# A change to a kernel

A Trainium2 kernel in Tile for eight cores. Each change is traced through the code before it is run; then its result is given, and at the end why.

## The inputs

From the reference program:

~~~python
D_MODEL = 1024
BATCH = 1
SEQ = 256
DEPTH = 4
N_MIXERS = 3
SB_HEADS = 16
SB_HEAD_DIM = D_MODEL // SB_HEADS
SB_BLOCK = 128
SSD_EXPAND = 2
SSD_D_INNER = SSD_EXPAND * D_MODEL
SSD_HEAD_DIM = 64
SSD_HEADS = SSD_D_INNER // SSD_HEAD_DIM
SSD_GROUPS = 8
SSD_HPG = SSD_HEADS // SSD_GROUPS
SSD_STATE = 128
SSD_CONV = 4
SSD_CHUNK = 128
SSD_CONV_DIM = SSD_D_INNER + 2 * SSD_GROUPS * SSD_STATE
SSD_IN_DIM = SSD_D_INNER + SSD_CONV_DIM + SSD_HEADS
SSD_NORM_GROUP = SSD_D_INNER // SSD_GROUPS
SC_WIDTH = 3
D_FF = 2816
RMS_EPS = 1e-6
N_SB_LAYERS = (DEPTH + 2) // 3
N_SSD_LAYERS = (DEPTH + 1) // 3
N_SC_LAYERS = DEPTH // 3
kernel_name = "hybrid_sb_ssd_shortconv_macaron"
_drawn_inputs = setup_float32
def setup_float32(seed: int = 0) -> dict:
    key = jax.random.key(0)
    ks = jax.random.split(key, 24)
    f32 = jnp.float32
    def wn(k, shape, fan_in):
        return jax.random.normal(k, shape, f32) * (fan_in ** -0.5)
    def gain(k, shape):
        return 1.0 + 0.01 * jax.random.normal(k, shape, f32)
    dt0 = jnp.exp(jax.random.uniform(ks[14], (N_SSD_LAYERS, SSD_HEADS), f32)
                  * (np.log(0.1) - np.log(0.001)) + np.log(0.001))
    dt_bias = dt0 + jnp.log(-jnp.expm1(-dt0))
    return {
        "x": jax.random.normal(ks[0], (BATCH, SEQ, D_MODEL), f32),
        "ffn1_norm": gain(ks[1], (DEPTH, D_MODEL)),
        "ffn1_w_gu": wn(ks[2], (DEPTH, D_MODEL, 2 * D_FF), D_MODEL),
        "ffn1_w_down": wn(ks[3], (DEPTH, D_FF, D_MODEL), D_FF),
        "mix_norm": gain(ks[4], (DEPTH, D_MODEL)),
        "ffn2_norm": gain(ks[5], (DEPTH, D_MODEL)),
        "ffn2_w_gu": wn(ks[6], (DEPTH, D_MODEL, 2 * D_FF), D_MODEL),
        "ffn2_w_down": wn(ks[7], (DEPTH, D_FF, D_MODEL), D_FF),
        "sb_w_qkv": wn(ks[8], (N_SB_LAYERS, D_MODEL, 3 * D_MODEL), D_MODEL),
        "sb_w_o": wn(ks[9], (N_SB_LAYERS, D_MODEL, D_MODEL), D_MODEL),
        "ssd_w_in": wn(ks[10], (N_SSD_LAYERS, D_MODEL, SSD_IN_DIM), D_MODEL),
        "ssd_conv_w": wn(ks[11], (N_SSD_LAYERS, SSD_CONV, SSD_CONV_DIM), SSD_CONV),
        "ssd_conv_b": 0.01 * jax.random.normal(ks[12], (N_SSD_LAYERS, SSD_CONV_DIM), f32),
        "ssd_dt_bias": dt_bias,
        "ssd_a_log": jnp.log(jax.random.uniform(ks[15], (N_SSD_LAYERS, SSD_HEADS), f32, 1.0, 16.0)),
        "ssd_d": gain(ks[16], (N_SSD_LAYERS, SSD_HEADS)),
        "ssd_norm": gain(ks[17], (N_SSD_LAYERS, SSD_D_INNER)),
        "ssd_w_out": wn(ks[18], (N_SSD_LAYERS, SSD_D_INNER, D_MODEL), SSD_D_INNER),
        "sc_w_in": wn(ks[19], (N_SC_LAYERS, D_MODEL, 3 * D_MODEL), D_MODEL),
        "sc_conv_w": wn(ks[20], (N_SC_LAYERS, SC_WIDTH, D_MODEL), SC_WIDTH),
        "sc_w_out": wn(ks[21], (N_SC_LAYERS, D_MODEL, D_MODEL), D_MODEL),
        "final_norm": gain(ks[22], (D_MODEL,)),
    }
def setup_float32(seed=0):
    import zlib
    import numpy as np
    out = dict(_drawn_inputs(seed))
    spreads = {}
    factors = {'ffn1_norm': 5.483,
     'mix_norm': 2.973,
     'ffn2_norm': 7.427,
     'ssd_conv_b': 26.811,
     'ssd_d': 64.0,
     'ssd_norm': 56.256,
     'final_norm': 31.819}
    for name, (base, spread) in spreads.items():
        noise = np.random.default_rng([zlib.crc32(name.encode()), seed]).standard_normal(out[name].shape)
        drawn = base * np.exp(spread * noise) if base else spread * noise
        out[name] = __import__('jax').numpy.asarray(drawn.astype(out[name].dtype))
    for name, factor in factors.items():
        out[name] = (out[name] * factor).astype(out[name].dtype)
    return out
def setup_inputs():
    return {k: jnp.asarray(v).astype(jnp.bfloat16) for k, v in setup_float32(0).items()}
~~~

## The kernel

This version passes the check below.

~~~python
import numpy as np
import ml_dtypes
import concourse.bass as bass
from concourse import mybir
ACT = mybir.ActivationFunctionType
OP = mybir.AluOpType
BF = mybir.dt.bfloat16
F32 = mybir.dt.float32
SH8 = ("core_a", "core_b", "hbm")
GROUPS = [list(range(8))]
EPS = 1e-6
NEG = -1.0e30
NSUB = 12
SILU, LNEXP = "silu_and_others", "natural_log_exp_and_others"
DEPTH = 4
def input_shard_spec():
    return {
        "ffn1_w_down": (None, SH8, None),
        "ffn2_w_down": (None, SH8, None),
        "sb_w_o": (None, SH8, None),
        "ssd_w_out": (None, SH8, None),
        "sc_w_out": (None, SH8, None),
    }
class Kern:
    def __init__(self, tc, ins, outs, stack):
        self.tc, self.nc, self.ins, self.out = tc, tc.nc, ins, outs[0]
        ent = stack.enter_context
        self.cst = ent(tc.tile_pool(name="cst", bufs=1))
        self.wp = ent(tc.tile_pool(name="wts", bufs=4))
        self.w1 = ent(tc.tile_pool(name="wts1", bufs=1))
        self.act = ent(tc.tile_pool(name="act", bufs=2))
        self.ps = ent(tc.tile_pool(name="psg", bufs=4, space=bass.MemoryType.PSUM))
        self.psd = ent(tc.tile_pool(name="psd", bufs=2, space=bass.MemoryType.PSUM))
        self.pss = ent(tc.tile_pool(name="pss", bufs=2, space=bass.MemoryType.PSUM))
        self.pid = self.nc.sync.partition_id()
        self.bulk = []
        self.hooks = {}
        self.idle = []
    def defer(self, name, fn):
        self.hooks.setdefault(name, []).append(fn)
    def hook(self, name):
        for fn in self.hooks.pop(name, []):
            fn()
    def load(self, out, in_):
        d = self.nc.sync.dma_start(out, in_)
        if len(self.bulk) >= DEPTH + 6:
            self.tc.add_manual_dep(
                d.ins,
                self.bulk[-DEPTH].ins.name,
                mybir.DependencyInfo(mybir.DependencyClass.Sync, mybir.DependencyReason.DATA),
                reason="few loads ahead of an exchange",
            )
        self.bulk.append(d)
    def const(self, name, arr, dt, eng=None):
        np_dt = ml_dtypes.bfloat16 if dt == BF else np.float32
        table = self.nc.inline_tensor(np.ascontiguousarray(arr.astype(np_dt)), name=name + "_tab")
        t = self.cst.tile(list(arr.shape), dt, name=name)
        (eng or self.nc.sync).dma_start(t[:], table[:])
        return t
    def bank(self, name):
        return self.ps.tile([128, 512], F32, name=name, tag="gu")
    def small(self, name):
        return self.pss.tile([128, 512], F32, name=name, tag="ss")
    def setup(self):
        nc, cst, ins, pid = self.nc, self.cst, self.ins, self.pid
        self.table(SILU)
        x = ins["x"]
        self.xtm = cst.tile([128, 2, 1024], BF, name="xtm")
        xown = cst.tile([128, 2, 128], BF, name="xown")
        grow = cst.tile([13, 128], BF, name="grow")
        grow0 = cst.tile([8, 128], BF, name="grow0")
        nc.scalar.dma_start(self.xtm[:, 0, :], x[0, 0:128, :])
        self.ident = self.const("ident", np.eye(128), BF, nc.scalar)
        self.identf = cst.tile([128, 128], F32, name="identf")
        nc.gpsimd.tensor_copy(self.identf[:], self.ident[:])
        nc.scalar.dma_start(grow0[:], ins["ffn1_norm"][0].rearrange("(k p) -> k p", p=128))
        w0 = self.load_ffn(1, 0)
        nc.scalar.dma_start(self.xtm[:, 1, :], x[0, 128:256, :])
        for n, key in enumerate(("ffn1_norm", "mix_norm", "ffn2_norm")):
            nc.sync.dma_start(grow[n * 4 : n * 4 + 4, :], ins[key][:, bass.ds(pid * 128, 128)])
        nc.sync.dma_start(grow[12:13, :], ins["final_norm"][bass.ds(pid * 128, 128)].unsqueeze(0))
        nc.sync.dma_start(
            xown[:], x[0].rearrange("(h t) f -> t h f", h=2)[:, :, bass.ds(pid * 128, 128)]
        )
        self.mhalf = cst.tile([128, 1], F32, name="mhalf")
        nc.vector.memset(self.mhalf[:], -0.5)
        self.ones_c = cst.tile([128, 1], BF, name="ones_c")
        nc.vector.memset(self.ones_c[:], 1.0 / 1024.0)
        self.ones_8 = cst.tile([8, 1], F32, name="ones_8")
        nc.vector.memset(self.ones_8[:], 1.0)
        self.ones_f = cst.tile([128, 128], F32, name="ones_f")
        nc.gpsimd.memset(self.ones_f[:], 1.0)
        self.ones_n = cst.tile([128, 128], BF, name="ones_n")
        nc.gpsimd.memset(self.ones_n[:], 1.0 / 256.0)
        self.ones_r = cst.tile([1, 128], BF, name="ones_r")
        nc.gpsimd.memset(self.ones_r[:], 1.0)
        self.eps = cst.tile([128, 1], F32, name="eps")
        nc.vector.memset(self.eps[:], EPS)
        self.ones_8f = cst.tile([8, 128], F32, name="ones_8f")
        nc.vector.memset(self.ones_8f[:], 1.0)
        self.q2 = [cst.tile([128, 2, 128], BF, name=f"q2_{h}") for h in range(2)]
        for h in range(2):
            nc.gpsimd.memset(self.q2[h][:], 0.0)
        self.raw = cst.tile([128, 4, 259], BF, name="raw")
        nc.gpsimd.memset(self.raw[:, :, 0:3], 0.0)
        self.chb = cst.tile([128, 258], F32, name="chb")
        nc.gpsimd.memset(self.chb[:, 0:2], 0.0)
        self.xg, self.recv, self.ssall = self.shared
        self.msg = [cst.tile([128, 8, 128], BF, name=f"msg{h}") for h in range(2)]
        self.xag = [cst.tile([128, 128], BF, name=f"xag{h}") for h in range(2)]
        self.ssrow = [cst.tile([1, 128], F32, name=f"ssrow{h}") for h in range(2)]
        self.xres = [cst.tile([128, 128], F32, name=f"xres{h}") for h in range(2)]
        self.xresg = [cst.tile([128, 128], F32, name=f"xresg{h}") for h in range(2)]
        self.ms0 = [None, None]
        p = self.pss.tile([128, 8], BF, name="pt_g0", tag="ss")
        nc.tensor.transpose(p[:], grow0[:], self.ident[0:8, 0:8])
        self.gain0 = cst.tile([128, 8], F32, name="gain0")
        nc.vector.tensor_copy(self.gain0[:], p[:])
        self.first_x(0)
        def own():
            p = self.pss.tile([128, 13], BF, name="pt_g", tag="ss")
            nc.tensor.transpose(p[:], grow[:], self.ident[0:13, 0:13])
            self.gown = cst.tile([128, 13], F32, name="gown")
            nc.vector.tensor_copy(self.gown[:], p[:])
            p = self.pss.tile([128, 2, 128], BF, name="pt_o", tag="ss")
            for h in range(2):
                nc.tensor.transpose(p[:, h, :], xown[:, h, :], self.ident[:])
            for h in range(2):
                nc.scalar.copy(self.xres[h][:], p[:, h, :])
                nc.vector.tensor_scalar(self.xresg[h][:], p[:, h, :], self.gcol(1), None, OP.mult)
        self.defer("G", lambda: (self.first_x(1), self.defer("G", own)))
        return w0
    def first_x(self, h):
        nc = self.nc
        p = self.ps.tile([128, 8, 128], BF, name="pt_x", tag="gu")
        for k in range(8):
            nc.tensor.transpose(p[:, k, :], self.xtm[:, h, k * 128 : (k + 1) * 128], self.ident[:])
        nc.vector.tensor_tensor(
            self.xg[h][:, 0:4, :], p[:, 0:4, :], self.gain0[:, 0:4].unsqueeze(2).to_broadcast([128, 4, 128]), OP.mult
        )
        nc.vector.tensor_tensor(
            self.xg[h][:, 4:8, :], p[:, 4:8, :], self.gain0[:, 4:8].unsqueeze(2).to_broadcast([128, 4, 128]), OP.mult
        )
        junk = self.act.tile([128, 1024], BF, name="junk", tag="junk", bufs=1)
        ms = self.act.tile([128, 1], F32, name="ms0", tag="ms0")
        nc.scalar.activation(junk[:], self.xtm[:, h, :], ACT.Square, accum_out=ms[:])
        self.ms0[h] = ms
    def gcol(self, s):
        col = 12 if s == NSUB else (s % 3) * 4 + s // 3
        return self.gown[:, col : col + 1]
    def load_late(self):
        nc, cst, ins, pid = self.nc, self.cst, self.ins, self.pid
        i = np.arange(128)
        self.ntri = self.const("ntri", -(i[:, None] > i[None, :]).astype(np.float32), BF)
        self.nones = self.const("nones", -np.ones((128, 128)), BF)
        neg = np.where(i[:, None] < i[None, :], 0.0, NEG)
        self.aneg = self.const("aneg", np.stack([neg] * 2, 1), BF)
    def load_ssd_params(self):
        nc, cst, ins, pid = self.nc, self.cst, self.ins, self.pid
        i = np.arange(128)
        self.triu = self.const("triu", (i[:, None] <= i[None, :]).astype(np.float32), F32)
        neg = np.where(i[:, None] <= i[None, :], 0.0, NEG)
        self.sneg = self.const("sneg", np.stack([neg] * 4, 1), BF)
        self.brow = cst.tile([1, 4, 128], BF, name="brow")
        r = self.srows = cst.tile([25, 128], BF, name="srows")
        cw = ins["ssd_conv_w"][0]
        cb = ins["ssd_conv_b"]
        nc.sync.dma_start(r[0:8, :], cw[:, bass.ds(pid * 256, 256)].rearrange("k (c p) -> k c p", c=2))
        nc.sync.dma_start(r[8:12, :], cw[:, bass.ds(2048 + pid * 128, 128)])
        nc.sync.dma_start(r[12:16, :], cw[:, bass.ds(3072 + pid * 128, 128)])
        nc.sync.dma_start(r[16:18, :], cb[0, bass.ds(pid * 256, 256)].rearrange("(c p) -> c p", c=2))
        nc.sync.dma_start(self.brow[:, 0:2, :], cb[:, bass.ds(pid * 256, 256)].rearrange("o (c p) -> o c p", c=2))
        nc.sync.dma_start(self.brow[:, 2, :], cb[:, bass.ds(2048 + pid * 128, 128)])
        nc.sync.dma_start(self.brow[:, 3, :], cb[:, bass.ds(3072 + pid * 128, 128)])
        nc.sync.dma_start(r[18:19, :], cb[:, bass.ds(2048 + pid * 128, 128)])
        nc.sync.dma_start(r[19:20, :], cb[:, bass.ds(3072 + pid * 128, 128)])
        nc.sync.dma_start(r[20:22, :], ins["ssd_norm"][0, bass.ds(pid * 256, 256)].rearrange("(c p) -> c p", c=2))
        nc.sync.dma_start(r[22:25, :], ins["sc_conv_w"][0, :, bass.ds(pid * 128, 128)])
        hr = self.hrow = cst.tile([1, 12], BF, name="hrow")
        for n, key in enumerate(("ssd_dt_bias", "ssd_a_log", "ssd_d")):
            nc.sync.dma_start(hr[:, n * 4 : n * 4 + 4], ins[key][:, bass.ds(pid * 4, 4)])
    def prep_ssd(self):
        nc, cst = self.nc, self.cst
        p = self.pss.tile([128, 25], BF, name="pt_s", tag="ss")
        nc.tensor.transpose(p[:], self.srows[:], self.ident[0:25, 0:25])
        self.sp = cst.tile([128, 25], F32, name="sparam")
        nc.vector.tensor_copy(self.sp[:], p[:])
        p = self.small("pt_h")
        nc.tensor.matmul(p[:, 0:12], self.ones_r[:], self.hrow[:], start=True, stop=True)
        self.hp = cst.tile([128, 12], F32, name="hparam")
        nc.vector.tensor_copy(self.hp[:], p[:, 0:12])
        self.nega = cst.tile([128, 4], F32, name="nega")
        nc.scalar.activation(self.nega[:], self.hp[:, 4:8], ACT.Exp)
        nc.vector.tensor_scalar(self.nega[:], self.nega[:], -1.0, None, OP.mult)
        self.dch = cst.tile([128, 2], F32, name="dch")
        for c in range(2):
            for e in range(2):
                nc.vector.tensor_copy(
                    self.dch[e * 64 : e * 64 + 64, c : c + 1],
                    self.hp[e * 64 : e * 64 + 64, 8 + 2 * c + e : 9 + 2 * c + e],
                )
        self.diag = cst.tile([128, 4, 4, 128], BF, name="diag")
        def one(c, k):
            col = (k * 2 + c) if c < 2 else (8 + (c - 2) * 4 + k)
            nc.gpsimd.tensor_scalar(
                self.diag[:, c, k, :], self.ident[:], self.sp[:, col : col + 1], None, OP.mult
            )
        self.dskip = cst.tile([128, 2, 128], BF, name="dskip")
        for c in range(2):
            nc.vector.tensor_scalar(self.dskip[:, c, :], self.ident[:], self.dch[:, c : c + 1], None, OP.mult)
        self.idle += [lambda c=c, k=k: one(c, k) for c in range(4) for k in range(4)]
    def load_ffn(self, which, layer):
        pid = self.pid
        gu = self.wp.tile([128, 8, 704], BF, name="wgu", tag="wgu")
        wd = self.wp.tile([128, 3, 1024], BF, name="wd", tag="wd")
        src = self.ins[f"ffn{which}_w_gu"][layer].rearrange("(k p) f -> p k f", p=128)
        for a in range(2):
            for kk in range(4):
                ks = slice(kk * 2, kk * 2 + 2)
                self.load(gu[:, ks, a * 352 : a * 352 + 352], src[:, ks, bass.ds(a * 2816 + pid * 352, 352)])
        sd = self.ins[f"ffn{which}_w_down"][layer]
        for m, n in ((0, 128), (1, 128), (2, 96)):
            self.load(wd[0:n, m, :], sd[m * 128 : m * 128 + n, :])
        return gu, wd
    def load_3(self, key, j, out_key):
        pid = self.pid
        w = self.w1.tile([128, 8, 384], BF, name="w3", tag="w3")
        src = self.ins[key][j].rearrange("(k p) f -> p k f", p=128)
        for n in range(3):
            for kk in range(2):
                ks = slice(kk * 4, kk * 4 + 4)
                self.load(w[:, ks, n * 128 : n * 128 + 128], src[:, ks, bass.ds(n * 1024 + pid * 128, 128)])
        wo = self.w1.tile([128, 1024], BF, name="wo", tag="wo")
        self.load(wo[:], self.ins[out_key][j])
        return w, wo
    def load_ssd(self):
        pid = self.pid
        w = self.w1.tile([128, 8, 772], BF, name="wssd")
        src = self.ins["ssd_w_in"][0].rearrange("(k p) f -> p k f", p=128)
        for dst, off, n in ((256, 2048, 256), (512, 4096, 128), (640, 5120, 128), (0, 0, 256)):
            for kk in range(2):
                ks = slice(kk * 4, kk * 4 + 4)
                self.load(w[:, ks, dst : dst + n], src[:, ks, bass.ds(off + pid * n, n)])
        self.load(w[:, :, 768:772], src[:, :, bass.ds(6144 + pid * 4, 4)])
        wo = self.w1.tile([128, 2, 1024], BF, name="wso")
        so = self.ins["ssd_w_out"][0].rearrange("(k p) f -> p k f", p=128)
        for k in range(2):
            self.load(wo[:, k, :], so[:, k, :])
        return w, wo
    def load_sub(self, s):
        layer, part = divmod(s, 3)
        if part != 1:
            return self.load_ffn(1 if part == 0 else 2, layer)
        if layer % 3 == 0:
            return self.load_3("sb_w_qkv", layer // 3, "sb_w_o")
        if layer % 3 == 1:
            return self.load_ssd()
        return self.load_3("sc_w_in", 0, "sc_w_out")
    def next_sem(self):
        s = self.cc.sems[self.sem_i]
        self.sem_i += 1
        return s
    def r_tok(self, h, p):
        nc = self.nc
        b = self.act.tile([128, 1], F32, name="rsq", tag="rsq")
        if self.ms0[h] is not None:
            nc.vector.tensor_scalar(b[:], self.ms0[h][:], 1.0 / 1024.0, EPS, OP.mult, OP.add)
            self.ms0[h] = None
        else:
            nc.tensor.matmul(p[:, 256:257], self.ssall[h][:], self.ones_8[:], start=True, stop=True)
            nc.vector.tensor_scalar(b[:], p[:, 256:257], EPS, None, OP.add)
        r = self.act.tile([128, 1], F32, name="rtok", tag="rtok", bufs=4)
        nc.gpsimd.tensor_tensor(r[:], b[:], self.mhalf[:], OP.pow)
        return r
    def r_both(self, h, p):
        nc = self.nc
        nc.tensor.matmul(p[:, 0:128], self.ones_8f[:], self.ssall[h][:], start=True, stop=True)
        nc.tensor.matmul(p[:, 128:129], self.ssall[h][:], self.ones_8[:], start=True, stop=True)
        return self.rsqrt(p[:, 0:129], 129, "rboth")
    def rsqrt(self, ms, n, tag):
        nc = self.nc
        r = self.act.tile([128, n], F32, name="rs", tag=tag)
        nc.scalar.activation(r[:], ms, ACT.Ln, bias=self.eps[:])
        nc.scalar.activation(r[:], r[:], ACT.Exp, scale=-0.5)
        return r
    def out_proj(self, h, s, parts, scale):
        nc = self.nc
        pd = [self.psd.tile([128, 4, 128], F32, name="pd", tag="pd") for _ in range(2)]
        n = len(parts)
        for i, (lhs, rhs, pre) in enumerate(parts):
            if pre is not None:
                pre()
            for f in range(8):
                nc.tensor.matmul(
                    pd[f // 4][:, f % 4, :],
                    lhs(f),
                    rhs,
                    start=i == 0 and f % 4 == 0,
                    stop=i == n - 1,
                    skip_group_check=True,
                )
        msg = self.msg[h]
        for b in range(2):
            nc.scalar.activation(msg[:, 4 * b : 4 * b + 2, :], pd[b][:, 0:2, :], ACT.Copy, scale=scale)
            nc.vector.tensor_scalar(msg[:, 4 * b + 2 : 4 * b + 4, :], pd[b][:, 2:4, :], scale, None, OP.mult)
        self.hook("S3")
        self.broadcast(self.recv[h], self.msg[h], rearrange="R p S f -> S p R f")
        keep = {}
        self.defer("S1", lambda: self.owner_sum(h, s, keep))
        self.defer("S2", lambda: self.owner_stats(h, s, keep))
    def broadcast(self, dst, src, **pattern):
        sem = self.next_sem()
        n = self.cc.remote_dma_broadcast_einops(dst[:], src[:], remote_sem=sem, **pattern)
        self.cc.wait_inc(sem, n, acquire=[dst[:]])
    def owner_sum(self, h, s, keep):
        nc = self.nc
        p = keep["p"] = self.small("psum")
        for k in range(8):
            nc.tensor.matmul(p[:, 0:128], self.ident[:], self.recv[h][:, k, :], start=k == 0, stop=k == 7)
        nc.vector.scalar_tensor_tensor(
            self.xag[h][:], p[:, 0:128], self.gcol(s + 1), self.xresg[h][:], OP.mult, OP.add
        )
        self.broadcast(self.xg[h], self.xag[h], repeat="R p f -> S p R f")
        def rest():
            nc.vector.tensor_tensor(self.xres[h][:], p[:, 0:128], self.xres[h][:], OP.add)
            sq = keep["sq"] = self.act.tile([128, 128], BF, name="sq", tag="sq")
            nc.scalar.activation(sq[:], self.xres[h][:], ACT.Square)
        self.defer("S1b", rest)
    def owner_stats(self, h, s, keep):
        self.hook("S1b")
        nc, p = self.nc, keep["p"]
        nc.tensor.matmul(p[0:1, 128:256], self.ones_c[:], keep["sq"][:], start=True, stop=True)
        nc.scalar.copy(self.ssrow[h][:], p[0:1, 128:256])
        self.broadcast(self.ssall[h], self.ssrow[h], repeat="R p f -> S (R p) f")
        if s + 2 <= NSUB:
            self.defer(
                "S3",
                lambda: nc.scalar.activation(self.xresg[h][:], self.xres[h][:], ACT.Copy, scale=self.gcol(s + 2)),
            )
    def proj(self, out, w, lo, n, h):
        for k in range(8):
            self.nc.tensor.matmul(out, w[:, k, lo : lo + n], self.xg[h][:, k, :], start=k == 0, stop=k == 7)
    def proj_tok(self, out, w, lo, n, h, mid=None):
        for k in range(8):
            if k == 4 and mid is not None:
                mid()
            self.nc.tensor.matmul(out, self.xg[h][:, k, :], w[:, k, lo : lo + n], start=k == 0, stop=k == 7)
    def rb(self, r, n):
        return r[:, 0:128].unsqueeze(1).to_broadcast([128, n, 128])
    def table(self, name):
        self.nc.scalar.preload_act_table_set(name)
    def ffn(self, h, s, w):
        nc = self.nc
        gu, wd = w
        sizes = (128, 128, 96)
        pg = self.bank("pgate")
        pr = self.small("pr")
        rs = []
        self.proj_tok(pg[:, 0:352], gu, 0, 352, h, lambda: rs.append(self.r_tok(h, pr)))
        r = rs[0]
        self.hook("G")
        pt = self.pss.tile([128, 3, 128], BF, name="pth", tag="ss")
        hs, ht, pu = [], [], []
        for m in range(3):
            hs.append(self.act.tile([128, 128], BF, name="hs", tag=f"hs{m}"))
            ht.append(self.act.tile([128, 128], BF, name="ht", tag=f"ht{m}"))
        def up(m):
            pu.append(self.bank("pup"))
            self.proj_tok(pu[m][:, 0 : sizes[m]], gu, 352 + m * 128, sizes[m], h)
        def mul(m):
            n = sizes[m]
            nc.vector.scalar_tensor_tensor(
                hs[m][:, 0:n], pu[m][:, 0:n], r[:], sg[:, m * 128 : m * 128 + n], OP.mult, OP.mult
            )
        def tr(m):
            n = sizes[m]
            nc.tensor.transpose(pt[0:n, m, :], hs[m][:, 0:n], self.ident[:])
            nc.scalar.copy(ht[m][0:n, :], pt[0:n, m, :])
        sg = self.act.tile([128, 352], F32, name="sg", tag="sg")
        nc.scalar.activation(sg[:], pg[:, 0:352], ACT.Silu, scale=r[:])
        up(0)
        mul(0)
        up(1)
        mul(1)
        self.hook("S1")
        tr(0)
        self.hook("S1b")
        up(2)
        mul(2)
        tr(1)
        pre = (None, lambda: (self.hook("S2"), tr(2)), None)
        parts = [
            (lambda f, m=m, n=n: wd[0:n, m, f * 128 : f * 128 + 128], ht[m][0:n, :], pre[m])
            for m, n in enumerate(sizes)
        ]
        self.out_proj(h, s, parts, 0.5)
        for fn in self.idle[:4]:
            fn()
        self.idle = self.idle[4:]
    def softplus(self, out, z, shape, tag):
        nc = self.nc
        a = self.act.tile(shape, F32, name="spa", tag=tag + "a")
        nc.scalar.activation(a[:], z, ACT.Abs)
        nc.scalar.activation(a[:], a[:], ACT.Exp, scale=-1.0)
        nc.scalar.activation(out, a[:], ACT.Ln, bias=1.0)
    def attention(self, h, s, w, st):
        nc = self.nc
        wqkv, wo = w
        if h == 0:
            self.table(LNEXP)
        p = self.bank("pqkv")
        pr = self.small("pr")
        rs = []
        def stats():
            nc.tensor.matmul(pr[:, 0:1], self.ssall[h][:], self.ones_8[:], start=True, stop=True)
            rs.append(self.rsqrt(pr[:, 0:1], 1, "ratt"))
        self.proj_tok(p[:, 0:384], wqkv, 0, 384, h, stats)
        r = rs[0]
        qk = self.act.tile([128, 256], BF, name="qk", tag="qk")
        v = self.act.tile([128, 128], BF, name="v", tag="v")
        nc.scalar.activation(qk[:], p[:, 0:256], ACT.Copy, scale=r[:])
        nc.vector.tensor_scalar(v[:], p[:, 256:384], r[:], None, OP.mult)
        yield
        if h == 0:
            self.hook("S1")
        pt = self.pss.tile([128, 2, 128], BF, name="ptq", tag="ss")
        for a in range(2):
            nc.tensor.transpose(pt[:, a, :], qk[:, a * 128 : a * 128 + 128], self.ident[:])
        q = self.q2[h]
        kt = self.act.tile([128, 128], BF, name="kt", tag="kt")
        for e in range(2):
            es = slice(e * 64, e * 64 + 64)
            nc.vector.tensor_scalar(q[es, e, :], pt[es, 0, :], 0.125, None, OP.mult)
        nc.scalar.copy(kt[:], pt[:, 1, :])
        st["k"].append(kt)
        st["v"].append(v)
        nb = h + 1
        n = 2 * nb
        pz = self.bank("pz").rearrange("p (b t) -> p b t", b=4)
        for kb in range(nb):
            o = pz[:, 2 * kb : 2 * kb + 2, :]
            nc.tensor.matmul(o, st["k"][kb][:], q[:], start=True, stop=kb < h)
            if kb == h:
                nc.tensor.matmul(o, self.ident[:], self.aneg[:], start=False, stop=True)
        if h == 0:
            self.hook("S2")
        l1 = self.act.tile([128, 4, 128], F32, name="l1", tag="l1")
        self.softplus(l1[:, 0:n, :], pz[:, 0:n, :], [128, n, 128], f"sp{n}")
        sp = self.act.tile([128, 4, 128], BF, name="spl", tag="spl")
        nc.vector.scalar_tensor_tensor(sp[:, 0:n, :], pz[:, 0:n, :], 0.0, l1[:, 0:n, :], OP.max, OP.add)
        lb = self.act.tile([128, 4, 128], F32, name="lb", tag="lb")
        nc.vector.scalar_tensor_tensor(lb[:, 0:n, :], pz[:, 0:n, :], 0.0, l1[:, 0:n, :], OP.min, OP.subtract)
        yield
        if h == 1:
            self.hook("S1")
        ptl = self.bank("ptl").rearrange("p (b t) -> p b t", b=4)
        for e in range(2):
            for kb in range(nb):
                o = ptl[:, kb * 2 + e, :]
                nc.tensor.matmul(o, self.ntri[:], sp[:, kb * 2 + e, :], start=True, stop=kb == h)
                if kb < h:
                    nc.tensor.matmul(o, self.nones[:], sp[:, 2 + e, :], start=False, stop=True)
        arg = self.act.tile([128, 4, 128], F32, name="arg", tag="arg")
        nc.vector.tensor_tensor(arg[:, 0:n, :], lb[:, 0:n, :], ptl[:, 0:n, :], OP.add)
        att = self.act.tile([128, 4, 128], BF, name="att", tag="att")
        nc.scalar.activation(att[:, 0:n, :], arg[:, 0:n, :], ACT.Exp)
        if h == 1 and s == 1:
            self.prep_ssd()
        if h == 1:
            self.table(SILU)
        yield
        po = self.bank("po")
        for e in range(2):
            for kb in range(nb):
                nc.tensor.matmul(
                    po[e * 64 : e * 64 + 64, 0:128],
                    st["v"][kb][:, e * 64 : e * 64 + 64],
                    att[:, kb * 2 + e, :],
                    start=kb == 0,
                    stop=kb == nb - 1,
                )
        if h == 1:
            self.hook("S2")
        ot = self.act.tile([128, 128], BF, name="ot", tag="ot")
        nc.vector.tensor_copy(ot[:], po[:, 0:128])
        self.out_proj(h, s, [(lambda f: wo[:, f * 128 : f * 128 + 128], ot[:], None)], 1.0)
        yield
    ATT_ORDER = (0, 0, 0, 1, 0, 1, 1, 1)
    def silu(self, out, v, tmp):
        nc = self.nc
        nc.scalar.activation(tmp, v, ACT.Exp, scale=-1.0)
        nc.scalar.activation(tmp, tmp, ACT.Ln, bias=1.0)
        nc.scalar.activation(tmp, tmp, ACT.Exp, scale=-1.0)
        nc.vector.tensor_tensor(out, v, tmp, OP.mult)
    def ssd(self, h, s, w, st):
        nc = self.nc
        win, wo = w
        t0 = 128 * h
        if h == 0:
            self.table(LNEXP)
        px = self.bank("px").rearrange("p (c t) -> p c t", c=4)
        pr = self.small("pr")
        for k in range(8):
            nc.tensor.matmul(pr[:, 264:268], self.xg[h][:, k, :], win[:, k, 768:772], start=k == 0, stop=k == 7)
        for c in (2, 3):
            self.proj(px[:, c, :], win, 256 + c * 128, 128, h)
        r = self.r_both(h, pr)
        for c in (0, 1):
            self.proj(px[:, c, :], win, 256 + c * 128, 128, h)
        dtr = self.act.tile([128, 4], F32, name="dtr", tag="dtr")
        nc.vector.scalar_tensor_tensor(dtr[:], pr[:, 264:268], r[:, 128:129], self.hp[:, 0:4], OP.mult, OP.add)
        tb = slice(3 + t0, 131 + t0)
        nc.vector.tensor_tensor(self.raw[:, 2:4, tb], px[:, 2:4, :], self.rb(r, 2), OP.mult)
        dl = self.act.tile([128, 4], F32, name="dl", tag="dl")
        self.softplus(dl[:], dtr[:], [128, 4], "spd")
        dt = self.act.tile([128, 4], F32, name="dt", tag="dt")
        nc.vector.scalar_tensor_tensor(dt[:], dtr[:], 0.0, dl[:], OP.max, OP.add)
        dta = self.act.tile([128, 4], F32, name="dta", tag="dta")
        nc.vector.tensor_tensor(dta[:], dt[:], self.nega[:], OP.mult)
        nc.vector.tensor_tensor(self.raw[:, 0:2, tb], px[:, 0:2, :], self.rb(r, 2), OP.mult)
        yield
        pc = self.bank("pc").rearrange("p (c t) -> p c t", c=4)
        xc = self.act.tile([128, 4, 128], BF, name="xc", tag="xc")
        ex = self.act.tile([128, 4, 128], F32, name="ex", tag="ex")
        def conv(cs):
            for c in cs:
                for k in range(4):
                    nc.tensor.matmul(
                        pc[:, c, :],
                        self.diag[:, c, k, :],
                        self.raw[:, c, t0 + k : t0 + k + 128],
                        start=k == 0,
                        stop=False,
                    )
                nc.tensor.matmul(pc[:, c, :], self.brow[:, c, :], self.ones_r[:], start=False, stop=True)
        pal = self.bank("pal").rearrange("p (c t) -> p c t", c=4)
        if h == 0:
            self.hook("S1")
        conv((2, 3))
        nc.tensor.matmul(pr[:, 272:276], self.triu[:], dta[:], start=True, stop=True)
        nc.tensor.matmul(pr[:, 276:280], self.ones_f[:], dta[:], start=True, stop=True)
        if h == 0:
            nc.tensor.matmul(pal[:], self.ident[:], self.sneg[:], start=True, stop=False, skip_group_check=True)
        for i in range(4):
            nc.tensor.matmul(
                pal[:, i, :],
                dta[:, i : i + 1].to_broadcast([128, 128]),
                self.triu[:],
                start=h == 1 and i == 0,
                stop=h == 0,
                skip_group_check=True,
            )
        ac = self.act.tile([128, 8], F32, name="ac", tag="ac")
        nc.vector.tensor_scalar(ac[:], pr[:, 272:280], -1.0, None, OP.mult)
        self.silu(xc[:, 2:4, :], pc[:, 2:4, :], ex[:, 2:4, :])
        if h == 1:
            ea = self.act.tile([128, 4, 128], F32, name="ea", tag="ea", bufs=1)
            nc.scalar.activation(ea[:], pal[:], ACT.Exp)
        conv((0, 1))
        if h == 1:
            nc.tensor.matmul(pal[:], self.ident[:], self.sneg[:], start=False, stop=True, skip_group_check=True)
        dec = self.act.tile([128, 4, 128], F32, name="dec", tag="dec")
        for i in range(4):
            nc.scalar.activation(dec[:, i, :], pal[:, i, :], ACT.Exp, bias=ac[:, i : i + 1])
        if h == 0:
            te = self.act.tile([128, 4], F32, name="te", tag="te")
            nc.vector.tensor_tensor(te[:], ac[:, 0:4], ac[:, 4:8], OP.subtract)
            nc.scalar.activation(te[:], te[:], ACT.Exp)
        self.silu(xc[:, 0:2, :], pc[:, 0:2, :], ex[:, 0:2, :])
        pz = self.bank("pzs")[:, 0:256].rearrange("p (c t) -> p c t", c=2)
        for c in range(2):
            self.proj(pz[:, c, :], win, c * 128, 128, h)
        zs = self.act.tile([128, 2, 128], F32, name="zs", tag="zs")
        zg = self.act.tile([128, 2, 128], F32, name="zg", tag="zg")
        if h == 0:
            self.hook("S2")
        yield
        pcb = self.bank("pcb")
        nc.tensor.matmul(pcb[:, 0:128], xc[:, 2, :], xc[:, 3, :], start=True, stop=True)
        nt = 3 if h == 0 else 2
        ptx = self.ps.tile([128, 3, 128], BF, name="ptx", tag="gu")
        for c in range(nt):
            nc.tensor.transpose(ptx[:, c, :], xc[:, c, :], self.ident[:])
        wt = self.act.tile([128, 4, 128], BF, name="wt", tag="wt")
        for c in range(2):
            nc.vector.tensor_tensor(
                wt[:, 2 * c : 2 * c + 2, :],
                dec[:, 2 * c : 2 * c + 2, :],
                pcb[:, 0:128].unsqueeze(1).to_broadcast([128, 2, 128]),
                OP.mult,
            )
        xd = self.act.tile([128, 4, 64], BF, name="xd", tag="xd")
        nc.vector.tensor_tensor(
            xd[:],
            ptx[:, 0:2, :].rearrange("p c (e d) -> p (c e) d", e=2),
            dt[:].unsqueeze(2).to_broadcast([128, 4, 64]),
            OP.mult,
        )
        if h == 1:
            ce = self.act.tile([128, 4, 128], BF, name="ce", tag="ce", bufs=1)
            nc.vector.tensor_tensor(ce[:], ea[:], xc[:, 3, :].unsqueeze(1).to_broadcast([128, 4, 128]), OP.mult)
        nc.vector.tensor_tensor(zs[:], pz[:], self.rb(r, 2), OP.mult)
        self.silu(zg[:], zs[:], ex[:, 0:2, :])
        py = self.bank("py")[:, 0:256].rearrange("p (c t) -> p c t", c=2)
        for c in range(2):
            nc.tensor.matmul(py[:, c, :], self.dskip[:, c, :], xc[:, c, :], start=True, stop=False, skip_group_check=True)
            for e in range(2):
                i = 2 * c + e
                o = py[e * 64 : e * 64 + 64, c, :]
                nc.tensor.matmul(o, xd[:, i, :], wt[:, i, :], start=False, stop=h == 0, skip_group_check=True)
                if h == 1:
                    nc.tensor.matmul(
                        o, st["s"][:, i * 64 : i * 64 + 64], ce[:, i, :], start=False, stop=True, skip_group_check=True
                    )
        y = self.act.tile([128, 2, 128], F32, name="y", tag="y")
        nc.vector.tensor_tensor(y[:], py[:], zg[:], OP.mult)
        ysq = self.act.tile([128, 2, 128], BF, name="ysq", tag="ysq")
        nc.scalar.activation(ysq[:], y[:], ACT.Square)
        if h == 1:
            self.hook("S1")
        yield
        pn = self.small("pn")
        for c in range(2):
            nc.tensor.matmul(pn[:, 0:128], self.ones_n[:], ysq[:, c, :], start=c == 0, stop=c == 1)
        rn = self.rsqrt(pn[:, 0:128], 128, "rn")
        if h == 0:
            bt = self.act.tile([128, 128], BF, name="bt", tag="bt", bufs=1)
            nc.scalar.copy(bt[:], ptx[:, 2, :])
        else:
            self.table(SILU)
        yn = self.act.tile([128, 2, 128], BF, name="yn", tag="yn")
        for c in range(2):
            nc.vector.scalar_tensor_tensor(yn[:, c, :], y[:, c, :], self.sp[:, 20 + c : 21 + c], rn[:], OP.mult, OP.mult)
        if h == 1:
            self.hook("S2")
        parts = [(lambda f, c=c: wo[:, c, f * 128 : f * 128 + 128], yn[:, c, :], None) for c in range(2)]
        self.out_proj(h, s, parts, 1.0)
        if h == 0:
            xte = self.act.tile([128, 4, 64], BF, name="xte", tag="xte", bufs=1)
            nc.vector.tensor_tensor(xte[:], xd[:], te[:].unsqueeze(2).to_broadcast([128, 4, 64]), OP.mult)
            pst = self.bank("pst")
            nc.tensor.matmul(pst[:, 0:256], bt[:], xte[:].rearrange("p a b -> p (a b)"), start=True, stop=True)
            st["s"] = self.act.tile([128, 256], BF, name="state", tag="state", bufs=1)
            nc.scalar.copy(st["s"][:], pst[:, 0:256])
        yield
    SSD_ORDER = (0, 0, 0, 1, 0, 1, 1, 1)
    def shortconv(self, h, s, w, st):
        nc = self.nc
        win, wo = w
        if h == 0:
            self.table(LNEXP)
        p = self.bank("psc")[:, 0:384].rearrange("p (c t) -> p c t", c=3)
        for c in range(3):
            self.proj(p[:, c, :], win, c * 128, 128, h)
        pr = self.small("pr")
        r = self.r_both(h, pr)
        self.hook("S1")
        t = self.act.tile([128, 3, 128], F32, name="tsc", tag="tsc")
        nc.vector.tensor_tensor(t[:], p[:], self.rb(r, 3), OP.mult)
        t0 = 128 * h
        nc.vector.tensor_tensor(self.chb[:, 2 + t0 : 130 + t0], t[:, 1, :], t[:, 2, :], OP.mult)
        u = self.act.tile([128, 128], F32, name="u", tag="u")
        nc.vector.tensor_scalar(u[:], self.chb[:, t0 : t0 + 128], self.sp[:, 22:23], None, OP.mult)
        for k in (1, 2):
            nc.vector.scalar_tensor_tensor(
                u[:], self.chb[:, t0 + k : t0 + k + 128], self.sp[:, 22 + k : 23 + k], u[:], OP.mult, OP.add
            )
        y = self.act.tile([128, 128], BF, name="ysc", tag="ysc")
        nc.vector.tensor_tensor(y[:], u[:], t[:, 0, :], OP.mult)
        self.hook("S2")
        if h == 1:
            self.table(SILU)
        self.out_proj(h, s, [(lambda f: wo[:, f * 128 : f * 128 + 128], y[:], None)], 1.0)
        yield
    SC_ORDER = (0, 1)
    def final_transpose(self, h):
        nc = self.nc
        pt = self.ps.tile([128, 1024], BF, name="ptf", tag="gu")
        for k in range(8):
            nc.tensor.transpose(pt[:, k * 128 : k * 128 + 128], self.xg[h][:, k, :], self.ident[:])
        return pt
    def final(self, h, pt):
        nc = self.nc
        r = self.r_tok(h, self.small("prf"))
        o = self.act.tile([128, 1024], BF, name="o", tag="o")
        nc.scalar.activation(o[:, 0:512], pt[:, 0:512], ACT.Copy, scale=r[:])
        nc.sync.dma_start(self.out[0, h * 128 : h * 128 + 128, 0:512], o[:, 0:512])
        nc.vector.tensor_scalar(o[:, 512:1024], pt[:, 512:1024], r[:], None, OP.mult)
        nc.sync.dma_start(self.out[0, h * 128 : h * 128 + 128, 512:1024], o[:, 512:1024])
    def run(self):
        w = {}
        w[0] = self.setup()
        plan = {0: [6], 1: [7], 2: [8], 3: [9], 5: [11], 7: [10]}
        w[1] = self.load_sub(1)
        self.load_late()
        w[2] = self.load_sub(2)
        w[3] = self.load_sub(3)
        self.load_ssd_params()
        w[4] = self.load_sub(4)
        w[5] = self.load_sub(5)
        for s in range(NSUB):
            layer, part = divmod(s, 3)
            if part != 1:
                for h in range(2):
                    self.ffn(h, s, w[s])
            else:
                fn, order = (
                    (self.attention, self.ATT_ORDER),
                    (self.ssd, self.SSD_ORDER),
                    (self.shortconv, self.SC_ORDER),
                )[layer % 3]
                st = {"k": [], "v": []}
                gens = [fn(h, s, w[s], st) for h in range(2)]
                for h in order:
                    next(gens[h])
            for n in plan.get(s, []):
                w[n] = self.load_sub(n)
        pt0 = self.final_transpose(0)
        self.hook("S1")
        self.hook("S2")
        self.final(0, pt0)
        self.final(1, self.final_transpose(1))
def kernel(tc, ins, outs):
    from contextlib import ExitStack
    eng = mybir.EngineType
    with ExitStack() as stack:
        k = Kern(tc, ins, outs, stack)
        shared_shapes = [([128, 8, 128], BF), ([128, 8, 128], BF), ([8, 128], F32)]
        bufs = [
            [k.cst.tile(shape, dt, name=f"sh{n}_{h}") for h in range(2)] for n, (shape, dt) in enumerate(shared_shapes)
        ]
        k.shared = bufs
        shared = [t[:] for pair in bufs for t in pair]
        with tc.collective(replica_groups=GROUPS, shared_outs=shared, sems=72) as cc:
            k.cc, k.sem_i = cc, 0
            with tc.manual_schedule(engines={eng.PE, eng.Activation, eng.DVE, eng.Pool, eng.SP}):
                k.run()
~~~

## The check

Each version is built for the chip and then run in the instruction-level simulator with its race detector on. The run must end, and the outputs must be finite and agree with the reference within bounds. A version can fail by a data race, a semaphore race, a deadlock, NaN or inf, wrong values, a read of memory that it has not written, or a refusal by the build. The simulator fills memory that was never written with NaN and refuses most reads of bytes that still belong to an earlier tile. Tile gives a tile its slot at its first write; tiles of one tag take their slots in the order in which the code first writes them, while other ready work may be reordered; a deadlock over slots is found when the kernel is built. The race detector takes semaphore waits and drains, with what follows from them, as order. Queue order serves between TensorE's matmuls and transposes, except in the row-tile case below; on another engine it does not order a compute instruction's write after an earlier compute instruction's read, whatever the distance. It also counts as data races, when nothing orders them, two engines on one PSUM bank and 32-partition quadrant, reads included; two matmuls from different row tiles of one tiling mode into one bank and quadrant; and two Pool instructions in which different Q7 cores both read or both write the same 16 partitions, the cores being counted from each operand's start partition. A wait on an engine's compute instruction covers its earlier compute instructions. Most reads of SBUF or PSUM bytes last written under another tensor's name are refused, padding included.

## Change 1, to the kernel above

~~~diff
--- before.py
+++ after.py
@@ -33,7 +33,7 @@
         self.psd = ent(tc.tile_pool(name="psd", bufs=2, space=bass.MemoryType.PSUM))
         self.pss = ent(tc.tile_pool(name="pss", bufs=2, space=bass.MemoryType.PSUM))
         self.pid = self.nc.sync.partition_id()
-        self.bulk = []
+        self.queue, self.issued, self.last = [], 0, {}
         self.hooks = {}
         self.idle = []
     def defer(self, name, fn):
@@ -42,20 +42,30 @@
         for fn in self.hooks.pop(name, []):
             fn()
     def load(self, out, in_):
-        d = self.nc.sync.dma_start(out, in_)
-        if len(self.bulk) >= DEPTH + 6:
-            self.tc.add_manual_dep(
-                d.ins,
-                self.bulk[-DEPTH].ins.name,
-                mybir.DependencyInfo(mybir.DependencyClass.Sync, mybir.DependencyReason.DATA),
-                reason="few loads ahead of an exchange",
-            )
-        self.bulk.append(d)
+        self.queue.append((out, in_))
+    def pump(self, n, after=None):
+        for out, in_ in self.queue[:n]:
+            d = self.nc.sync.dma_start(out, in_)
+            if after is not None:
+                self.tc.add_manual_dep(
+                    d.ins,
+                    after.ins.name,
+                    mybir.DependencyInfo(mybir.DependencyClass.Sync, mybir.DependencyReason.DATA),
+                    reason="exchanges go ahead of loads",
+                )
+                after = None
+        self.queue = self.queue[n:]
+        self.issued += n
+    def need(self, s):
+        self.pump(max(0, self.last[s] - self.issued))
     def const(self, name, arr, dt, eng=None):
         np_dt = ml_dtypes.bfloat16 if dt == BF else np.float32
         table = self.nc.inline_tensor(np.ascontiguousarray(arr.astype(np_dt)), name=name + "_tab")
         t = self.cst.tile(list(arr.shape), dt, name=name)
-        (eng or self.nc.sync).dma_start(t[:], table[:])
+        if eng is None:
+            self.load(t[:], table[:])
+        else:
+            eng.dma_start(t[:], table[:])
         return t
     def bank(self, name):
         return self.ps.tile([128, 512], F32, name=name, tag="gu")
@@ -74,7 +84,8 @@
         self.identf = cst.tile([128, 128], F32, name="identf")
         nc.gpsimd.tensor_copy(self.identf[:], self.ident[:])
         nc.scalar.dma_start(grow0[:], ins["ffn1_norm"][0].rearrange("(k p) -> k p", p=128))
-        w0 = self.load_ffn(1, 0)
+        w0 = self.load_sub(0)
+        self.pump(11)
         nc.scalar.dma_start(self.xtm[:, 1, :], x[0, 128:256, :])
         for n, key in enumerate(("ffn1_norm", "mix_norm", "ffn2_norm")):
             nc.sync.dma_start(grow[n * 4 : n * 4 + 4, :], ins[key][:, bass.ds(pid * 128, 128)])
@@ -165,20 +176,20 @@
         r = self.srows = cst.tile([25, 128], BF, name="srows")
         cw = ins["ssd_conv_w"][0]
         cb = ins["ssd_conv_b"]
-        nc.sync.dma_start(r[0:8, :], cw[:, bass.ds(pid * 256, 256)].rearrange("k (c p) -> k c p", c=2))
-        nc.sync.dma_start(r[8:12, :], cw[:, bass.ds(2048 + pid * 128, 128)])
-        nc.sync.dma_start(r[12:16, :], cw[:, bass.ds(3072 + pid * 128, 128)])
-        nc.sync.dma_start(r[16:18, :], cb[0, bass.ds(pid * 256, 256)].rearrange("(c p) -> c p", c=2))
-        nc.sync.dma_start(self.brow[:, 0:2, :], cb[:, bass.ds(pid * 256, 256)].rearrange("o (c p) -> o c p", c=2))
-        nc.sync.dma_start(self.brow[:, 2, :], cb[:, bass.ds(2048 + pid * 128, 128)])
-        nc.sync.dma_start(self.brow[:, 3, :], cb[:, bass.ds(3072 + pid * 128, 128)])
-        nc.sync.dma_start(r[18:19, :], cb[:, bass.ds(2048 + pid * 128, 128)])
-        nc.sync.dma_start(r[19:20, :], cb[:, bass.ds(3072 + pid * 128, 128)])
-        nc.sync.dma_start(r[20:22, :], ins["ssd_norm"][0, bass.ds(pid * 256, 256)].rearrange("(c p) -> c p", c=2))
-        nc.sync.dma_start(r[22:25, :], ins["sc_conv_w"][0, :, bass.ds(pid * 128, 128)])
+        self.load(r[0:8, :], cw[:, bass.ds(pid * 256, 256)].rearrange("k (c p) -> k c p", c=2))
+        self.load(r[8:12, :], cw[:, bass.ds(2048 + pid * 128, 128)])
+        self.load(r[12:16, :], cw[:, bass.ds(3072 + pid * 128, 128)])
+        self.load(r[16:18, :], cb[0, bass.ds(pid * 256, 256)].rearrange("(c p) -> c p", c=2))
+        self.load(self.brow[:, 0:2, :], cb[:, bass.ds(pid * 256, 256)].rearrange("o (c p) -> o c p", c=2))
+        self.load(self.brow[:, 2, :], cb[:, bass.ds(2048 + pid * 128, 128)])
+        self.load(self.brow[:, 3, :], cb[:, bass.ds(3072 + pid * 128, 128)])
+        self.load(r[18:19, :], cb[:, bass.ds(2048 + pid * 128, 128)])
+        self.load(r[19:20, :], cb[:, bass.ds(3072 + pid * 128, 128)])
+        self.load(r[20:22, :], ins["ssd_norm"][0, bass.ds(pid * 256, 256)].rearrange("(c p) -> c p", c=2))
+        self.load(r[22:25, :], ins["sc_conv_w"][0, :, bass.ds(pid * 128, 128)])
         hr = self.hrow = cst.tile([1, 12], BF, name="hrow")
         for n, key in enumerate(("ssd_dt_bias", "ssd_a_log", "ssd_d")):
-            nc.sync.dma_start(hr[:, n * 4 : n * 4 + 4], ins[key][:, bass.ds(pid * 4, 4)])
+            self.load(hr[:, n * 4 : n * 4 + 4], ins[key][:, bass.ds(pid * 4, 4)])
     def prep_ssd(self):
         nc, cst = self.nc, self.cst
         p = self.pss.tile([128, 25], BF, name="pt_s", tag="ss")
@@ -190,8 +201,6 @@
         self.hp = cst.tile([128, 12], F32, name="hparam")
         nc.vector.tensor_copy(self.hp[:], p[:, 0:12])
         self.nega = cst.tile([128, 4], F32, name="nega")
-        nc.scalar.activation(self.nega[:], self.hp[:, 4:8], ACT.Exp)
-        nc.vector.tensor_scalar(self.nega[:], self.nega[:], -1.0, None, OP.mult)
         self.dch = cst.tile([128, 2], F32, name="dch")
         for c in range(2):
             for e in range(2):
@@ -250,12 +259,15 @@
     def load_sub(self, s):
         layer, part = divmod(s, 3)
         if part != 1:
-            return self.load_ffn(1 if part == 0 else 2, layer)
-        if layer % 3 == 0:
-            return self.load_3("sb_w_qkv", layer // 3, "sb_w_o")
-        if layer % 3 == 1:
-            return self.load_ssd()
-        return self.load_3("sc_w_in", 0, "sc_w_out")
+            w = self.load_ffn(1 if part == 0 else 2, layer)
+        elif layer % 3 == 0:
+            w = self.load_3("sb_w_qkv", layer // 3, "sb_w_o")
+        elif layer % 3 == 1:
+            w = self.load_ssd()
+        else:
+            w = self.load_3("sc_w_in", 0, "sc_w_out")
+        self.last[s] = self.issued + len(self.queue)
+        return w
     def next_sem(self):
         s = self.cc.sems[self.sem_i]
         self.sem_i += 1
@@ -304,14 +316,16 @@
             nc.scalar.activation(msg[:, 4 * b : 4 * b + 2, :], pd[b][:, 0:2, :], ACT.Copy, scale=scale)
             nc.vector.tensor_scalar(msg[:, 4 * b + 2 : 4 * b + 4, :], pd[b][:, 2:4, :], scale, None, OP.mult)
         self.hook("S3")
-        self.broadcast(self.recv[h], self.msg[h], rearrange="R p S f -> S p R f")
+        self.broadcast(self.recv[h], self.msg[h], 2, rearrange="R p S f -> S p R f")
         keep = {}
         self.defer("S1", lambda: self.owner_sum(h, s, keep))
         self.defer("S2", lambda: self.owner_stats(h, s, keep))
-    def broadcast(self, dst, src, **pattern):
+    def broadcast(self, dst, src, loads, **pattern):
         sem = self.next_sem()
         n = self.cc.remote_dma_broadcast_einops(dst[:], src[:], remote_sem=sem, **pattern)
+        trig = self.cc.last_trigger
         self.cc.wait_inc(sem, n, acquire=[dst[:]])
+        self.pump(loads, trig)
     def owner_sum(self, h, s, keep):
         nc = self.nc
         p = keep["p"] = self.small("psum")
@@ -320,7 +334,7 @@
         nc.vector.scalar_tensor_tensor(
             self.xag[h][:], p[:, 0:128], self.gcol(s + 1), self.xresg[h][:], OP.mult, OP.add
         )
-        self.broadcast(self.xg[h], self.xag[h], repeat="R p f -> S p R f")
+        self.broadcast(self.xg[h], self.xag[h], 4, repeat="R p f -> S p R f")
         def rest():
             nc.vector.tensor_tensor(self.xres[h][:], p[:, 0:128], self.xres[h][:], OP.add)
             sq = keep["sq"] = self.act.tile([128, 128], BF, name="sq", tag="sq")
@@ -331,7 +345,7 @@
         nc, p = self.nc, keep["p"]
         nc.tensor.matmul(p[0:1, 128:256], self.ones_c[:], keep["sq"][:], start=True, stop=True)
         nc.scalar.copy(self.ssrow[h][:], p[0:1, 128:256])
-        self.broadcast(self.ssall[h], self.ssrow[h], repeat="R p f -> S (R p) f")
+        self.broadcast(self.ssall[h], self.ssrow[h], 0, repeat="R p f -> S (R p) f")
         if s + 2 <= NSUB:
             self.defer(
                 "S3",
@@ -464,8 +478,6 @@
         nc.vector.tensor_tensor(arg[:, 0:n, :], lb[:, 0:n, :], ptl[:, 0:n, :], OP.add)
         att = self.act.tile([128, 4, 128], BF, name="att", tag="att")
         nc.scalar.activation(att[:, 0:n, :], arg[:, 0:n, :], ACT.Exp)
-        if h == 1 and s == 1:
-            self.prep_ssd()
         if h == 1:
             self.table(SILU)
         yield
@@ -498,6 +510,8 @@
         t0 = 128 * h
         if h == 0:
             self.table(LNEXP)
+            nc.scalar.activation(self.nega[:], self.hp[:, 4:8], ACT.Exp)
+            nc.vector.tensor_scalar(self.nega[:], self.nega[:], -1.0, None, OP.mult)
         px = self.bank("px").rearrange("p (c t) -> p c t", c=4)
         pr = self.small("pr")
         for k in range(8):
@@ -691,15 +705,19 @@
         w = {}
         w[0] = self.setup()
         plan = {0: [6], 1: [7], 2: [8], 3: [9], 5: [11], 7: [10]}
+        self.load_late()
         w[1] = self.load_sub(1)
-        self.load_late()
+        self.pump(14)
+        self.load_ssd_params()
         w[2] = self.load_sub(2)
         w[3] = self.load_sub(3)
-        self.load_ssd_params()
         w[4] = self.load_sub(4)
         w[5] = self.load_sub(5)
         for s in range(NSUB):
             layer, part = divmod(s, 3)
+            self.need(s)
+            if s == 2:
+                self.defer("S1b", self.prep_ssd)
             if part != 1:
                 for h in range(2):
                     self.ffn(h, s, w[s])
~~~

### Trace

1. The diff, hunk by hunk.
 - `__init__`: `self.bulk` becomes `self.queue, self.issued, self.last`.
 - `load` only appends; `pump` issues `sync.dma_start` with one Sync edge on its first load; `need(s)` pumps up to `self.last[s]`. `const` queues tables unless an engine is given.
 - `setup`: `load_sub(0)`, then `pump(11)`.
 - `load_ssd_params`: fourteen direct DMAs become queued loads into `srows`, `brow`, `hrow`.
 - `prep_ssd`: the two `nega` instructions leave; they reappear in `ssd` at `h == 0` after `table(LNEXP)`.
 - `load_sub`: records `last[s]`.
 - `broadcast`: takes a load count (2, 4, 0) and pumps after the trigger.
 - `attention`: the `prep_ssd` call at `s == 1` goes.
 - `run`: `load_late` moves ahead of `load_sub(1)`, `pump(14)` follows, then params and w2 to w5; each `s` calls `need(s)`; at `s == 2`, `prep_ssd` is deferred to "S1b". Its PSUM tiles `pt_s` and `pt_h` carry tag "ss" of pool `pss`, `bufs=2`.

2. Counts of the queue. `load_ffn` appends 2*4 + 3 = 11, so `last[0]` = 11 and `pump(11)` empties the queue. `load_late` appends 3 tables and `load_3` appends 6 + 1 = 7: ten entries, `last[1]` = 21. `pump(14)` issues all ten but adds 14, so `issued` = 25 against 21 real loads. Does the excess of 4 make a later `need` come up short? `load_ssd_params` queues 2 tables, 11 rows and 3 head rows, 16 in all; w2 adds 11, so `last[2]` = 25 + 27 = 52. Both numbers carry the same excess, so the difference is right. An excess arises only when `self.queue[:n]` runs out, and then every earlier `last` is already met. Closed by `self.last[s] = self.issued + len(self.queue)`.

3. Are all operands written before they are read? `need(1)` is met by `pump(14)`, which carries `ntri`, `nones`, `aneg` and w1. The 16 parameter loads stand before w2 in the queue, and `need(2)` runs before `prep_ssd` is deferred, so `srows`, `hrow`, `triu`, `sneg` and `brow` have their DMAs traced before their readers. A middle trip: w6 is queued after s=0 and stands before w7, w8 and so on; `need(6)` reaches its end. The last: w10 is queued after s=7, behind w11 from s=5, and `need(10)` issues both. Closed.

4. Weight slots under the delayed writes. First writes of tag "wgu" come in the order 0, 2, 3, 5, 6, 8, 9, 11 over four slots. Number 6 takes the slot of 0 and is queued only after s=0 has been traced; 8 follows 2, 9 follows 3, 11 follows 5. Tag "w3" (one slot) goes 1, 7, 10, with 7 queued after s=1 and 10 after s=7. No load waits on a reader that is traced behind it. Closed.

5. The edge to the trigger. `trig = self.cc.last_trigger` is taken before `wait_inc`, and the load points back to an instruction already traced, so the edge runs forward in program order. The lines that define `last_trigger` are left out. The semaphore passed to each broadcast is still a fresh one from `next_sem`, and `wait_inc` is unchanged.

6. `nega`. Its tile is created in `prep_ssd` and first written in `ssd` at `h == 0` from `self.hp[:, 4:8]`; `dta` reads it further down in the same generator step. The ScalarE write, the VectorE rewrite in place and the VectorE read are dependencies Tile tracks. `Exp` runs with LNEXP in place; the Trainium skill's ScalarE page lists a set holding both exp and ln under that name. Closed. The 16 `one` calls run four per `ffn` at s=2 and s=3, four calls in all, so `diag` is complete before s=4.

7. Where does `prep_ssd` now run? Before s=2 the pending hooks come from `attention` at h=1: S1 = `owner_sum(1, 1)`, S2 = `owner_stats(1, 1)`. S1b is empty, so it becomes [`prep_ssd`]. In `ffn(0, 2)`, `self.hook("S1")` runs `owner_sum`, which defers `rest`, giving S1b = [`prep_ssd`, `rest`]. Then comes `tr(0)`, then `self.hook("S1b")`, so `prep_ssd` is traced before `rest`.

8. Who holds the two "ss" slots at that moment? The first writes in `ffn(0, 2)` are:
 - `pr`: the `ssall` matmul in `r_tok`, read at once by `tensor_scalar` and dead after it. Say slot A.
 - `psum`: the eight `ident` matmuls of `owner_sum`. Slot B.
 - `pth`: `nc.tensor.transpose(pt[0:n, m, :], ...)` in `tr(0)`. It takes A when `pr` is released.
 - `pt_s`: the transpose of `srows` in `prep_ssd`, which needs a third live slot.

9. Can A or B be free for `pt_s`? `psum` is still to be read by `rest` (`p[:, 0:128]`) and then written and read by `owner_stats` (`p[0:1, 128:256]`, `scalar.copy`). Both are traced after `prep_ssd`. `pth` is still to be written by `tr(1)` and `tr(2)`; the latter is called in `pre[1]`, after `hook("S2")`. So both slots are released only by instructions that stand behind the `srows` transpose on TensorE: `nc.tensor.matmul(p[0:1, 128:256], ...)` for B and `tr(2)` for A.

10. Could TensorE run those first? `run` is inside `tc.manual_schedule(engines={eng.PE, ...})`, which names all five engines, so the traced order is taken as each engine's order. The transpose of `srows` then waits for a slot that a later TensorE instruction must free. That is a cycle for any timing of the loads. A reordering would be the only escape, and its lines are left out; the manual schedule argues against it.

11. Does the old place explain why two slots sufficed? In `attention` at h=1, stage 3, only `psum` from S1 was live: `pr` and `ptq` had been read, and `pn`-like tiles do not exist there. So `pt_s` and then `pt_h` could take the other slot in turn. In the new place `pth` occupies that slot through `tr(0)`, one line earlier. The count of live tiles is three against `bufs=2`. PSUM has no spare either: the pools take 4 + 2 + 2 banks, and the Trainium skill's PSUM page gives 8 per partition.

12. Remaining places. `pt_h` would follow `pt_s` in one slot if `pt_s` had any. The `ffn` at h=1 has no `prep_ssd` and keeps two live tiles. In other `ffn` calls S1b holds only `rest`, which takes no PSUM tile, so they close.

13. Weighing. The queue's miscount is harmless, and the loads, `nega` and weight slots close. The slot cycle at s=2, h=0 follows from `tr(0)` standing between `hook("S1")` and `hook("S1b")`, and holds on every schedule that keeps TensorE's traced order. The forecast is a deadlock over the "ss" slots, found when the kernel is built.

Verdict before the run: it deadlocks (chance of passing: 5 in 100).

### Result

The version deadlocked.

~~~text
concourse.bass_interp.DeadlockException: Deadlock detected!
Tile pt_s_737 (needed by I-738, InstMatmult from kernel.py::196) is waiting for a slot of tag 'ss' of pool 'pss' (bufs=2); all of that tag's slots are held by psum_719, pth_690.
If the tiles on a line above must be live at the same time, raise bufs= for their tag or give some of them another tag.
Core 0, ins I-740, InstTensorCopy from kernel.py::198 deadlocked waiting for instruction I-738, InstMatmult from kernel.py::196 to complete in instruction I-740
Core 0, ins I-742, InstMatmult from kernel.py::200 deadlocked waiting for instruction I-738, InstMatmult from kernel.py::196 to start in instruction I-742
Core 0, ins I-744, InstTensorCopy from kernel.py::202 deadlocked waiting for instruction I-742, InstMatmult from kernel.py::200 to complete in instruction I-744
Core 0, ins I-744, InstTensorCopy from kernel.py::202 deadlocked waiting for instruction I-738, InstMatmult from kernel.py::196 to start in instruction I-744
Core 0, ins I-744, InstTensorCopy from kernel.py::202 deadlocked waiting for instruction I-740, InstTensorCopy from kernel.py::198 to start in instruction I-744
Core 0, ins I-747, InstTensorCopy from kernel.py::207 deadlocked waiting for instruction I-744, InstTensorCopy from kernel.py::202 to complete in instruction I-747
Core 0, ins I-748, InstTensorCopy from kernel.py::207 deadlocked waiting for instruction I-744, InstTensorCopy from kernel.py::202 to complete in instruction I-748
Core 0, ins I-748, InstTensorCopy from kernel.py::207 deadlocked waiting for instruction I-747, InstTensorCopy from kernel.py::207 to start in instruction I-748
Core 0, ins I-749, InstTensorCopy from kernel.py::207 deadlocked waiting for instruction I-748, InstT
~~~

## Trying a fix

Steps 8 and 9 found this fault: I-738, the srows transpose, needs a slot for pt_s_737 while psum_719 and pth_690 hold both of tag "ss". Hook "S2" supplies the missing release: owner_stats there makes psum's last read first, so prep_ssd can reuse that slot.

~~~diff
--- before.py
+++ after.py
@@ -718,5 +718,5 @@
             self.need(s)
             if s == 2:
-                self.defer("S1b", self.prep_ssd)
+                self.defer("S2", self.prep_ssd)
             if part != 1:
                 for h in range(2):
~~~

At s=2 the "S2" list becomes owner_stats(1, 1), then prep_ssd. pt_s follows psum in one slot and pt_h follows pt_s, while pth keeps the other until tr(2): two live tiles against bufs=2. The parameter loads still precede prep_ssd, and the 16 idle calls still start in this ffn and end at s=3. The remaining risk is a fault that the deadlock hid, likely in the loads' edges to last_trigger, whose lines are left out. Chance of passing: 86 in 100.

The patched version passed the check.

The run confirms that `prep_ssd` finds its slots in the "S2" list and that the deadlock hid no fault that the check finds. This holds on the checker only, since the patched version was not run on a chip. The patch cures the fault and keeps the rest of the change. It gives up the earlier place in S1b; `tr(2)` still stands behind `prep_ssd` on TensorE, while `up(2)` and `tr(1)` now stand before it. Calling `prep_ssd` from "S3" was not tried.

## Why change 1 failed

The rule is that a tile takes its slot at its first write. That it keeps the slot until its last accessor fits the holders that the message lists. With every engine named in `manual_schedule`, a first write cannot wait for a release that needs an instruction traced behind it on its own engine. Here the last reads of `psum` and `pth` are ScalarE copies, and each needs a TensorE instruction traced behind the `srows` transpose. Before the change, the call in `attention` at h=1 was safe because only `psum` was live there.

On a chip. The build stops while the instructions are being ordered, so no program exists and nothing reaches a chip.

The trace in hindsight. The forecast was right, and by the real cause. Steps 8 and 9 decided it. Step 12 is false in "In other `ffn` calls S1b holds only `rest`": in `ffn(0, 0)` nothing has been deferred to S1b, so it is empty. The counts recount correctly: 11, 21, 25, 52, and 16 `one` calls over four `ffn` calls. Step 5 rested on the unprinted definition of `last_trigger`, and step 10 assumed that `manual_schedule` keeps traced order. The deadlock supports step 10. The patched version keeps the queue, the edges and the `nega` move and passes, so it contradicts no verdict of steps 2 to 6. Step 3 is false, without harm, in "`need(10)` issues both": by count the pumps in `broadcast` have issued w11 by the end of s=8 and w10 by the end of s=9, so `need(10)` issues nothing.

To carry over. When a block that allocates tiles is moved under a manual schedule, list at each new first write the tiles of its tag that hold a slot and whose release depends on something that must come after that write, such as an instruction traced behind it on its engine. If that number plus the new tile exceeds `bufs`, the build deadlocks. A tile whose remaining accesses can all run without the new write only delays it.
